# A change to a kernel

A Trainium2 kernel in Tile for eight cores. Each change is traced through the code before it is run; then its result is given, and at the end why.

## The inputs

From the reference program:

~~~python
D_MODEL = 2048
BATCH = 1
SEQ = 256
DEPTH = 1
MIX_WIDTH = D_MODEL
GDN_WIDTH = MIX_WIDTH // 2
POOL_WIDTH = MIX_WIDTH - GDN_WIDTH
GDN_HEAD_DIM = 128
GDN_HEADS = GDN_WIDTH // GDN_HEAD_DIM
CONV_K = 4
CHUNK = 64
POOL_WINDOWS = (2, 4, 8, 16)
POOL_GROUPS = len(POOL_WINDOWS)
POOL_GROUP_DIM = POOL_WIDTH // POOL_GROUPS
MEM_LEN = 256
XATTN_HEADS = 4
XATTN_HEAD_DIM = D_MODEL // XATTN_HEADS
D_FF = 4 * D_MODEL
IN_COLS = 4 * GDN_WIDTH + 2 * GDN_HEADS + POOL_WIDTH
DEEPNORM_ALPHA = (2.0 * DEPTH) ** 0.25
DEEPNORM_BETA = (8.0 * DEPTH) ** -0.25
LN_EPS = 1e-5
NORM_EPS = 1e-6
kernel_name = "hybrid_gdn_pool_deepnorm_layer"
~~~

The reference program's inputs, by name, type and shape, before any split over the cores:

~~~text
x: bfloat16 [1, 256, 2048]
mem: bfloat16 [1, 256, 2048]
w_in: bfloat16 [1, 2048, 5136]
conv_w: bfloat16 [1, 4, 3072]
a_log: bfloat16 [1, 8]
dt_bias: bfloat16 [1, 8]
gdn_norm_w: bfloat16 [1, 128]
pool_w: bfloat16 [1, 4, 256, 256]
pool_scale: bfloat16 [1, 1024]
w_out: bfloat16 [1, 2048, 2048]
ln1_g: bfloat16 [1, 2048]
ln1_b: bfloat16 [1, 2048]
xq_w: bfloat16 [1, 2048, 2048]
xk_w: bfloat16 [1, 2048, 2048]
xv_w: bfloat16 [1, 2048, 2048]
xo_w: bfloat16 [1, 2048, 2048]
ln2_g: bfloat16 [1, 2048]
ln2_b: bfloat16 [1, 2048]
w_up: bfloat16 [1, 2048, 8192]
w_down: bfloat16 [1, 8192, 2048]
ln3_g: bfloat16 [1, 2048]
ln3_b: bfloat16 [1, 2048]
~~~

## The kernel

This version passes the check below. Parts that the changes do not touch are left out, as marked.

~~~python
import math
import numpy as np
import ml_dtypes
import concourse.bass as bass
from concourse import mybir
from concourse.libnrt import PhysicalAddress, get_dma_mask_from_physical, logical_to_physical_core_id
BF = mybir.dt.bfloat16
F32 = mybir.dt.float32
ACT = mybir.ActivationFunctionType
ALU = mybir.AluOpType
AX = mybir.AxisListType
ALPHA = 2.0 ** 0.25
# ... lines 13 to 42 left out
def _tables():
# ... lines 44 to 59 left out
    for k, nm in enumerate(("selm", "selv")):
# ... lines 61 to 68 left out
    band = np.zeros((8, 256, 256), np.float32)
# ... lines 70 to 76 left out
        band[k] = m / np.minimum(t[None, :] + 1, win) - np.eye(256)
    return tb, offs, tf, foffs, core, band.astype(ml_dtypes.bfloat16), np.eye(128).astype(ml_dtypes.bfloat16)
def kernel(tc, ins, outs):
# ... lines 80 to 83 left out
    tf_d = nc.inline_tensor(tf, name="tbl_f")
    core_d = nc.inline_tensor(core_np, name="tbl_core")
    band_d = nc.inline_tensor(band_np, name="tbl_band")
    pid = nc.sync.partition_id()
    pair = nc.s_assert_within(pid >> 1, 0, 3)
    par = nc.s_assert_within(pid & 1, 0, 1)
    parS = nc.s_assert_within(nc.scalar.partition_id() & 1, 0, 1)
    parV = nc.s_assert_within(nc.vector.partition_id() & 1, 0, 1)
    V, S, G, T = nc.vector, nc.scalar, nc.gpsimd, nc.tensor
    dma, gdma = nc.sync.dma_start, nc.gpsimd.dma_start
    ET = mybir.EngineType
    def copyS(out, in_, scale=1.0):
        return S.activation(out, in_, ACT.Identity, scale=scale)
    def copyV(out, in_):
        return V.tensor_copy(out, in_)
    def mm(out, lhsT, rhs, start=True, stop=True):
        return T.matmul(out, lhsT, rhs, start=start, stop=stop)
    def evac(n, out, in_):
        (copyS if n % 2 else copyV)(out, in_)
    def after(a, b):
        tc.add_manual_dep(a.ins, b.ins.name, mybir.DependencyInfo(mybir.DependencyClass.Sync, mybir.DependencyReason.DATA),
# ... lines 105 to 107 left out
    def pdma(w, **kw):
        d = dma(**kw)
        if len(paced) >= w:
            after(d, paced[-w])
        paced.append(d)
    def gate(ap):
        G.memset(ap, 0.0)
    units, posts = [], []
    def fill(n):
        while n > 0 and (units or posts):
            due = [q for q in posts if q[0] <= 0 or not units]
            if due:
                posts.remove(due[0])
                due[0][1]()
                continue
            units.pop(0)()
            for q in posts:
                q[0] -= 1
            n -= 1
# ... lines 127 to 129 left out
    def job(fns, post, lag=4):
        last = fns[-1]
        def tail():
            last()
            for n, p in enumerate(post if isinstance(post, list) else [post]):
                posts.append([p[0], p[1]] if isinstance(p, tuple) else [lag + 3 * n, p])
        units.extend(fns[:-1] + [tail])
    with tc.sbuf_pool(name="per", bufs=1) as per, tc.psum_pool(name="psF", bufs=4) as psF, \
# ... lines 138 to 140 left out
            return psF.tile([128, 512], F32, name=nm, tag="F")
        def bankC(nm):
            return psC.tile([128, 512], F32, name=nm, tag="C")
        def bankT(nm, f=False):
            return (psF if f else psC).tile([128, 1024], BF, name=nm, tag="F" if f else "C")
        identt = per.tile([128, 128], BF, name="identt")
        tbl = per.tile([128, tb.shape[1]], BF, name="tbl")
        tfl = per.tile([128, tf.shape[1]], F32, name="tfl")
        cor = per.tile([128, 18], F32, name="cor")
        ident = identt[:]
        def cb(k, p=128):
            o, n = offs[k]
            return tbl[0:p, o:o + n]
# ... lines 154 to 156 left out
        def bc(ap, n):
            return ap.unsqueeze(1).to_broadcast([128, n, 128])
# ... lines 159 to 169 left out
        epc = per.tile([128, 4], F32, name="epc")
# ... lines 171 to 173 left out
        E_L2, E_RMS, E_LN, E_ONE = range(4)
# ... lines 175 to 177 left out
        wout = per.tile([128, 16, 256], BF, name="wout", tag="w3")
        xo = per.tile([128, 16, 256], BF, name="xo", tag="w2")
        wq = [per.tile([128, 16, 256], BF, name=f"wq{a}", tag=f"w{a}") for a in range(2)]
        Ko = per.tile([128, 2, 256], BF, name="Ko")
        rx = {n: per.tile([128, 256], BF, name="rx_" + n) for n in "kvqz"}
        rx["K"] = per.tile([128, 2, 256], BF, name="rx_K")
        rx["p"] = per.tile([128, 2, 256], BF, name="rx_p")
        rx["b"] = per.tile([128, 4], F32, name="rx_b")
# ... lines 186 to 196 left out
        FG = [per.tile([128, 8, 256], BF, name=f"FG{j}") for j in range(2)]
        cols = per.tile([128, 128], F32, name="cols")
        xown = per.tile([128, 2, 256], BF, name="xown")
        lnr = per.tile([8, 4, 256], BF, name="lnr")
        shared = [Va, Mg, Mp, H1, S1, S2, PT, res] + H2 + rcv + FG + list(rx.values())
        cctx = tc.collective(replica_groups=GROUPS, shared_outs=[t[:] for t in shared], sems=len(shared))
        with cctx as cc:
            sem_of = {id(t): cc.sems[n] for n, t in enumerate(shared)}
            def bcast(dst, src, tile_, **pat):
                s = sem_of[id(tile_)]
                inc = cc.remote_dma_broadcast_einops(dst, src, remote_sem=s, **pat)
                cc.wait_inc(s, inc, acquire=[dst])
            def p2p(n, src):
                dst = rx[n]
                s = sem_of[id(dst)]
                for arm in tc.SwitchCoreId([ET.Pool], n=512):
# ... lines 213 to 216 left out
                    cc.remote_dma(dst[:], src, remote_sem=s, pid=pa.pnc, routing_id=pa.rid, dma_engine_mask=mask)
                cc.wait_inc(s, 16, acquire=[dst[:]])
            early = tc.sbuf_pool(name="early", bufs=1)
            ep = early.__enter__()
            wkt = {n: ep.tile([128, 8, 256], BF, name="w_" + n) for n in "kvqz"}
            wp = ep.tile([128, 8, 256], BF, name="wp")
            xT = ep.tile([128, 8, 256], BF, name="xT")
            xb = ep.tile([128, 2, 1024], BF, name="xb")
            xoN = ep.tile([128, 2, 256], BF, name="xoN")
            memT = ep.tile([128, 16, 256], BF, name="memT")
            xk = ep.tile([128, 16, 256], BF, name="xk")
            xv = ep.tile([128, 16, 256], BF, name="xv")
# ... lines 229 to 232 left out
            band = ep.tile([128, 2, 256], BF, name="band")
            pw = ep.tile([128, 2, 128], BF, name="pw")
            win = ins["w_in"][0]
            def wcols(start, n):
                return win[:, bass.ds(start, n)].rearrange("(j p) c -> p j c", p=128)
            def wload(t, nm, w=2):
                pdma(w, out=t, in_=ins[nm][0].rearrange("(j p) c -> p j c", p=128))
            sc1 = per.tile([128, 2], BF, name="sc1")
            G.memset(rows[:], 0.0)
            dma(out=identt[:], in_=id_d[:, :])
            for h in range(2):
                dma(out=xb[:, h, :], in_=ins["x"][0, h * 128:(h + 1) * 128, bass.ds(par * 1024, 1024)])
            dma(out=wba[:], in_=win[:, 4096:4112].rearrange("(j p) c -> p j c", p=128))
            for j in range(2):
                dma(out=wkt["k"][:, 4 * j:4 * j + 4, :], in_=win[j * 512:(j + 1) * 512, bass.ds(pair * 256 + 1024, 256)].rearrange("(j p) c -> p j c", p=128))
            dma(out=rowc[:], in_=ins["conv_w"][0].rearrange("k (s c) -> k s c", s=3)[:, :, bass.ds(pid * 128, 128)])
            dma(out=cor[:], in_=core_d[bass.ds(pid, 1), :, :].rearrange("o p c -> (o p) c"))
            gdma(out=sc1[:, 0:1], in_=ins["a_log"][0:1, :].partition_broadcast(128))
            gdma(out=sc1[:, 1:2], in_=ins["dt_bias"][0:1, :].partition_broadcast(128))
            gdma(out=rows[12:13, :], in_=ins["gdn_norm_w"][0:1, :])
# ... lines 253 to 258 stand in the diff
            for h in range(2):
                t = bankT("tr")
                for j in range(8):
# ... lines 262 to 268 stand in the diff
                mm(pps[n][:, w * 256:(w + 1) * 256], wkt[n][:, kt, w * 128:(w + 1) * 128], xT[:, kt, :], kt == 0, kt == 7)
            def send(n):
# ... lines 271 to 281 stand in the diff
                G.memset(pads[n][:, 0:3], 0.0)
            pba = bankC("pba")
            for h in range(2):
                for kt in range(8):
                    mm(pba[:, h * 16:(h + 1) * 16], xT[:, kt, h * 128:(h + 1) * 128], wba[:, kt, :], kt == 0, kt == 7)
            for kt in range(8):
                pj("k", 0, kt, bankC)
            for kt in range(8):
                pj("k", 1, kt, bankC)
            t = bankT("tr")
            T.transpose(t[:, 0:12], rowc[:], identt[0:12, 0:12])
            ba = ep.tile([128, 4, 8], F32, name="ba")
            bas = ep.tile([128, 8], F32, name="bas")
            for w, o in ((0, 10), (1, 0)):
                V.tensor_tensor(ba[:], pba[:, 0:32].rearrange("p (a b) -> p a b", b=8),
                                cor[:, o:o + 8].unsqueeze(1).to_broadcast([128, 4, 8]), ALU.mult)
                V.reduce_sum(bas[:, 4 * w:4 * w + 4], ba[:], AX.X)
# ... lines 299 to 321 stand in the diff
                return cols[:, n:n + 1]
            dg = ep.tile([128, 12, 128], BF, name="dg")
            def taps(s, E):
# ... lines 325 to 332 stand in the diff
                    pps[n] = pool("pc")
                mm(pps[n][:, 0:256], dg[:, 4 * s + j, :], pads[n][:, j:j + 256], j == 0, j == 3)
            ths = {}
            def silu(n, fin=None):
                def a():
                    ths[n] = ep.tile([128, 256], F32, name="th", tag="th", bufs=2)
                    S.activation(ths[n][:], pps[n][:, 0:256], ACT.Exp, scale=-1.0)
# ... lines 340 to 351 stand in the diff
            def norm(n, pool):
                ss = pool("ss")
                mm(ss[:, 0:256], cb("ones"), sqs[n][:])
                return ss
            def l2n(n, ss):
                rs = ep.tile([128, 256], F32, name="rs_" + n, tag="rs")
                powr(rs[:], ss[:, 0:256], E_L2, -0.5)
# ... lines 359 to 406 stand in the diff
            def ssq():
                state["ssq"] = norm("q", bankF)
            vb = ep.tile([128, 2, 128], BF, name="vb")
            def vtr():
                t = bankT("tr", True)
                for h in range(2):
                    T.transpose(t[:, h * 128:(h + 1) * 128], yy["v"][:, h * 128:(h + 1) * 128], ident)
                state["vt"] = t
            def vbs():
                for h in range(2):
                    V.tensor_scalar(vb[:, h, :], state["vt"][:, h * 128:(h + 1) * 128], beta[:, h:h + 1], None, ALU.mult)
            kdec = ep.tile([128, 128], BF, name="kdec")
            kbe = ep.tile([128, 128], BF, name="kbe")
            def ktr():
                t = bankT("tr", True)
                for h in range(2):
                    T.transpose(t[:, h * 128:(h + 1) * 128], kn[:, h * 128:(h + 1) * 128], ident)
                state["kt"] = t
            def kds():
                V.tensor_scalar(kdec[:], state["kt"][:, 0:128], ex2[:, 128:129], None, ALU.mult)
                V.tensor_scalar(kbe[:], state["kt"][:, 128:256], bes[:], None, ALU.mult)
            aT = ep.tile([128, 2, 128], BF, name="aT")
            qe = ep.tile([128, 128], BF, name="qe")
            def aqm():
                aq = bankF("aqp")
                for h in range(2):
                    hs = slice(h * 128, (h + 1) * 128)
                    mm(aq[:, hs], kn[:, hs], state["qn"][:, hs])
                state["aq"] = aq
            def aqs():
                V.scalar_tensor_tensor(aT[:], state["aq"][:, 0:256].rearrange("p (a b) -> p a b", a=2), sc, MB[:], ALU.mult, ALU.mult)
                V.tensor_tensor(qe[:], state["qn"][:, 128:256], qe_row[:], ALU.mult)
            zz = ep.tile([128, 256], BF, name="zz")
            def zpost():
                V.tensor_scalar(zz[:], yy["z"][:], col(12), None, ALU.mult)
            pt_ = ep.tile([128, 2, 256], BF, name="pt_")
            pld = ep.tile([128, 2, 256], BF, name="pld")
            mx = ep.tile([128, 256], BF, name="mx")
            def ppm(h, kt):
                if kt == 0 and h == 0:
                    state["pp"] = bankF("pp")
                mm(state["pp"][:, h * 256:(h + 1) * 256], xT[:, kt, h * 128:(h + 1) * 128], wp[:, kt, :], kt == 0, kt == 7)
            def psend():
                snd["p"] = ep.tile([128, 512], BF, name="snd_p")
# ... lines 451 to 457 stand in the diff
                    for h in range(2):
                        T.transpose(t[:, i * 256 + h * 128:i * 256 + (h + 1) * 128], xoN[:, h, i * 128:(i + 1) * 128], ident)
                state["xo"] = t
            def xop():
                copyV(xown[:].rearrange("p a b -> p (a b)"), state["xo"][:, 0:512])
            def bandm(ct, h):
                if ct == 0 and h == 0:
                    state["pq"] = bankF("pq")
                mm(state["pq"][:, ct * 256:(ct + 1) * 256], pt_[:, h, ct * 128:(ct + 1) * 128], band[:, h, :], h == 0, h == 1)
            def pwm(ct):
                if ct == 0:
                    state["pm"] = bankF("pm")
                mm(state["pm"][:, 0:256], pw[:, ct, :], pld[:, ct, :], ct == 0, ct == 1)
            def pmpost():
                S.activation(mx[:], state["pm"][:, 0:256], ACT.Identity, scale=col(13))
                bcast(Mp[:], mx[:], Mp, repeat="R p f -> S p R f")
            def mtr(b, h, j):
                if j == 0:
                    state["mt"] = bankT("tr", True)
                for e in range(2):
                    kt = b * 8 + j + e
                    T.transpose(state["mt"][:, (j + e) * 128:(j + e + 1) * 128], mb[:, h, kt * 128:(kt + 1) * 128], ident)
            def mtpost(b, h):
                t = state["mt"]
                return lambda: evac(1, memT[:, b * 8:(b + 1) * 8, h * 128:(h + 1) * 128], t[:].rearrange("p (j c) -> p j c", j=8))
            kvs = ep.tile([128, 2, 256], BF, name="kvs")
            def kvm(w, i, kt):
                if i == 0 and kt == 0:
                    state["pk", w] = bankF("pk")
                mm(state["pk", w][:, i * 256:(i + 1) * 256], (xk, xv)[w][:, kt, i * 128:(i + 1) * 128], memT[:, kt, :], kt == 0, kt == 15)
            def kvpost(w):
                if w == 0:
                    copyS(Ko[:].rearrange("p a b -> p (a b)"), state["pk", w][:])
                    p2p("K", Ko[:])
                    state["Ksent"] = True
                else:
                    copyS(kvs[:].rearrange("p a b -> p (a b)"), state["pk", w][:])
                    bcast(Va[:], kvs[:], Va, repeat="R p a f -> S p R a f")
            def memjob(b, h):
                us = [lambda j=j: mtr(b, h, j) for j in range(0, 8, 2)]
                def post():
                    t = state["mtb"].pop(0)[:].rearrange("p (j c) -> p j c", j=8)
                    for e in range(2):
                        evac(e, memT[:, b * 8 + e * 4:b * 8 + e * 4 + 4, h * 128:(h + 1) * 128], t[:, e * 4:e * 4 + 4])
                last = us[-1]
                def l2():
                    last()
                    state.setdefault("mtb", []).append(state["mt"])
# ... lines 506 to 511 stand in the diff
                T.transpose(t[:, 0:128], rows[:], ident)
# ... lines 513 to 537 stand in the diff
            for e, (m, c) in enumerate((("low", 0), ("tri", 1))):
                mm(p2[:, 128 + e:129 + e], cb(m), ghl[:, c:c + 1], True, False)
                mm(p2[:, 128 + e:129 + e], cb(m), ghl[:, 2 + c:3 + c], False, True)
            MB = ep.tile([128, 2, 128], BF, name="MB")
# ... lines 542 to 589 stand in the diff
                (copyV if h == 0 else copyS)(out, in_)
            FILL = 5
            for s in lv:
                nxt = ep.tile([128, 2, 2, 128], BF, name="XX", tag="XX", bufs=2)
                ypt = ep.tile([128, 2, 128], BF, name="Yt", tag="Yt", bufs=2)
                for h in range(2):
                    yp = bankC("yp")
# ... lines 597 to 602 stand in the diff
                    if s != 64:
                        mm(xp[:, 0:128], cur[h][:, 1, :], ypt[:, h, :])
                        mm(xp[:, 128:256], ypt[:, h, :], cur[h][:, 1, :])
                        cp(h, nxt[:, h].rearrange("p a b -> p (a b)"), xp[:, 0:256])
# ... lines 607 to 612 stand in the diff
                fill(1)
            fill(5)
            uw = bankC("uw")
            mm(uw[:, 0:128], cur[0][:, 1, :], vb[:, 0, :])
            mm(uw[:, 128:256], kbe[:], cur[1][:, 1, :])
            u1 = ep.tile([128, 128], BF, name="u1")
            nw2 = ep.tile([128, 128], BF, name="nw2")
            copyV(u1[:], uw[:, 0:128])
            copyS(nw2[:], uw[:, 128:256], scale=-1.0)
            fill(3)
            s1p = bankC("s1p")
            mm(s1p[:, 0:128], kdec[:], u1[:])
            s1 = ep.tile([128, 128], BF, name="s1")
            copyV(s1[:], s1p[:, 0:128])
            vnp = bankC("vnp")
            op = bankC("op")
            mm(vnp[:, 0:128], cur[1][:, 1, :], vb[:, 1, :], True, False)
            fill(3)
            mm(vnp[:, 0:128], nw2[:], s1[:], False, True)
            vn = ep.tile([128, 128], BF, name="vn")
            copyV(vn[:], vnp[:, 0:128])
            mm(op[:, 0:128], u1[:], aT[:, 0, :])
            mm(op[:, 128:256], s1[:], qe[:], True, False)
            fill(3)
            mm(op[:, 128:256], vn[:], aT[:, 1, :], False, True)
            osq = ep.tile([128, 256], BF, name="osq", tag="KK")
            S.activation(osq[:], op[:, 0:256], ACT.Square)
            ozz = ep.tile([128, 256], BF, name="ozz", tag="LT")
            V.tensor_tensor(ozz[:], op[:, 0:256], zz[:], ALU.mult)
            fill(3)
            msp = bankC("msp")
            mm(msp[:, 0:256], cb("mean128"), osq[:])
            rms = ep.tile([128, 256], F32, name="rms", tag="rs")
            powr(rms[:], msp[:, 0:256], E_RMS, -0.5)
# ... lines 647 to 656 stand in the diff
            src1 = per.tile([128, 8, 2, 130], BF, name="src1")
            sq1 = per.tile([128, 2, 256], BF, name="sq1")
            ph = [bankC("ph"), bankC("ph")]
            for i in range(2):
                for r in range(8):
                    mm(ph[i][:, 0:256], wout[:, 8 + r, i * 128:(i + 1) * 128], Mp[:, r, :], r == 0, False)
            copyV(src1[:, :, :, 128:130], cols[:, 16:20].rearrange("p (g i) -> p i g", g=2).unsqueeze(1).to_broadcast([128, 8, 2, 2]))
            def stats(hp_, sq, dst, nm):
                ps = bankC("st")
                for i in range(2):
                    mm(ps[0:2, 0:256], cb("e01")[:, 0:2], hp_[:, i, :], i == 0, False)
                    mm(ps[0:2, 0:256], cb("e01")[:, 2:4], sq[:, i, :], False, i == 1)
                st = per.tile([2, 512], BF, name=nm)
                copyV(st[:, 0:256], ps[0:2, 0:256])
                V.tensor_tensor(st[:, 256:512], ps[0:2, 0:256], st[:, 0:256], ALU.subtract)
                bcast(dst[:], st[:], dst, repeat="R p f -> S (R p) f")
            for i in range(2):
                for r in range(8):
                    mm(ph[i][:, 0:256], wout[:, r, i * 128:(i + 1) * 128], Mg[:, r, :], False, r == 7)
                V.scalar_tensor_tensor(h1p[:, i, :], xown[:, i, :], ALPHA, ph[i][:, 0:256], ALU.mult, ALU.add)
                S.activation(sq1[:, i, :], h1p[:, i, :], ACT.Square)
                V.tensor_scalar(src1[:, 0:2, i, 0:128], h1p[:, i, :].rearrange("p (t c) -> p t c", t=2), col(16 + i), None, ALU.mult)
            s1v = src1[:, :, :, 0:128]
            copyV(s1v[:, 2:4], s1v[:, 0:2])
            copyV(s1v[:, 4:6], s1v[:, 0:2])
            S.activation(s1v[:, 6:8], s1v[:, 0:2], ACT.Identity)
            bcast(H1[:].rearrange("p (r i) c -> p r (i c)", r=8), src1[:].rearrange("p s i c -> p s (i c)"), H1, rearrange="R p S f -> S p R f")
            gate(xo[0:1, 0, 0:1])
            wload(xo[:], "xo_w")
            fill(10)
# ... lines 687 to 689 left out
            latec = tc.sbuf_pool(name="late", bufs=1, reuse_waits="tile")
# ... lines 691 to 693 left out
            def ldup(j):
                pdma(2, out=wup[j][:], in_=ins["w_up"][0, :, j * 256:(j + 1) * 256].rearrange("(j p) c -> p j c", p=128))
            def lddn(j):
                wdn.append(per.tile([128, 8, 512], BF, name=f"wdn{j}", tag=f"w{(0, 1, 3, 2)[j]}"))
                pdma(2, out=wdn[j][:], in_=ins["w_down"][0, :, j * 512:(j + 1) * 512].rearrange("(j p) c -> p j c", p=128))
            ff = lp.tile([128, 8, 256], BF, name="ff")
            lnb = lp.tile([128, 4, 256], F32, name="lnb")
            gate(wup[0][0:1, 0, 0:1])
            for j in range(2):
                ldup(j)
            def um(hm, mt, ht):
                if mt == 0 and ht == 0:
                    state["u", hm] = bankF("pu")
                mm(state["u", hm][:, mt * 256:(mt + 1) * 256], Va[:, 2 * hm + ht // 2, ht % 2, mt * 128:(mt + 1) * 128],
                   xo[:, 4 * hm + ht, :], ht == 0, ht == 3)
            def upost(hm):
                return lambda: copyS(U[:, 2 * hm:2 * hm + 2, :].rearrange("p a b -> p (a b)"), state["u", hm][:])
# ... lines 711 to 713 left out
            def bstats(stt, nm):
                pb = bankC("pb")
                for e, k in enumerate(("selm", "selv")):
                    mm(pb[:, e * 256:(e + 1) * 256], cb(k, 16), stt[:, 0:256], True, False)
                    mm(pb[:, e * 256:(e + 1) * 256], cb(k, 16), stt[:, 256:512], False, True)
                m = lp.tile([128, 256], F32, name=nm + "m")
                v = lp.tile([128, 256], F32, name=nm + "v")
                V.tensor_scalar(m[:], pb[:, 0:256], -1.0, None, ALU.mult)
                V.tensor_tensor(v[:], m[:], m[:], ALU.mult)
                V.scalar_tensor_tensor(v[:], v[:], -1.0, pb[:, 256:512], ALU.mult, ALU.add)
                sd = lp.tile([128, 256], F32, name=nm + "s")
# ... lines 725 to 820 left out
            def residual():
                for th in range(2):
                    rv = res[:, th * 256:(th + 1) * 256]
                    jk = lp.tile([128, 256], F32, name="jk", tag="jk", bufs=2)
                    V.reduce_sum(resf[:, th, 0:1], rv, AX.X)
                    S.activation(jk[:], rv, ACT.Square, accum_out=resf[:, th, 1:2])
            def residual2():
                pr = bankC("pr")
                mm(pr[:, 0:4], cf("rowm"), resf[:].rearrange("p a b -> p (a b)"))
                copyV(rm[:].rearrange("p a b -> p (a b)"), pr[:, 0:4])
                for th in range(2):
                    V.tensor_tensor(rr[:, th, 0:1], rm[:, th, 0:1], rm[:, th, 0:1], ALU.mult)
                    V.tensor_tensor(rr[:, th, 1:2], rm[:, th, 1:2], rr[:, th, 0:1], ALU.subtract)
# ... lines 834 to 836 left out
                    G.tensor_scalar(r[:], res[:, th * 256:(th + 1) * 256], rm[:, th, 0:1], rr[:, th, 2:3], ALU.subtract, ALU.mult)
                    G.tensor_tensor(r[:], r[:], lnb[:, 0, :], ALU.mult)
                    G.tensor_tensor(r[:], r[:], lnb[:, 1, :], ALU.add)
                    G.tensor_scalar(r[:], r[:], ALPHA, None, ALU.mult)
            for f in range(8):
                pu = (bankF if f % 2 else bankC)("pup")
# ... lines 843 to 847 left out
                gw = lp.tile([128, 2], F32, name="gw", tag="gw", bufs=3)
                copyS(gw[:], pu[:, 256:258])
                ta = lp.tile([128, 256], F32, name="ta", tag="ta", bufs=3)
                V.scalar_tensor_tensor(ta[:], sd2[:], gw[:, 1:2], pu[:, 0:256], ALU.mult, ALU.add)
                V.scalar_tensor_tensor(ta[:], nm2[:], gw[:, 0:1], ta[:], ALU.mult, ALU.add)
# ... lines 853 to 857 left out
            def down(th, cbk):
                n = th * 4 + cbk
                pd = (bankF if n % 2 else bankC)("pd")
                for f in range(8):
                    mm(pd[:], ff[:, f, th * 128:(th + 1) * 128], wdn[cbk][:, f, :], f == 0, f == 7)
                sd = lp.tile([128, 512], BF, name="sd", tag="sd", bufs=4)
                evac(n, sd[:], pd[:])
                bcast(rcv[n][:], sd[:], rcv[n], rearrange="R (S p) f -> S (R p) f")
# ... lines 866 to 868 left out
            fin = [lp.tile([128, 256], BF, name=f"fin{th}") for th in range(2)]
            pz = [None, None]
            def red(th, cbk):
                if cbk == 0:
                    pz[th] = bankC("pz")
# ... lines 874 to 877 left out
            def lnA(th):
                V.scalar_tensor_tensor(y[th][:], pz[th][:, 0:256], rr[:, th, 3:4], r2[th][:], ALU.mult, ALU.add, accum_out=ys[th][:, 0:1])
                jk = lp.tile([128, 256], F32, name="jk", tag="jk", bufs=2)
                S.activation(jk[:], y[th][:], ACT.Square, accum_out=ys[th][:, 1:2])
                V.tensor_tensor(yg[th][:], y[th][:], lnb[:, 2, :], ALU.mult)
            def lnB(th):
                pr = bankC("pr2")
                a = ys[th]
                mm(pr[:, 0:2], cf("rowm"), a[:, 0:2])
                copyV(a[:, 2:4], pr[:, 0:2])
                V.tensor_tensor(a[:, 4:5], a[:, 2:3], a[:, 2:3], ALU.mult)
                V.tensor_tensor(a[:, 5:6], a[:, 3:4], a[:, 4:5], ALU.subtract)
                powr(a[:, 6:7], a[:, 5:6], E_LN, -0.5)
                V.tensor_scalar(a[:, 7:8], a[:, 6:7], a[:, 2:3], -1.0, ALU.mult, ALU.mult)
# ... lines 892 to 902 stand in the diff
            down(1, 1)
            for cbk in range(4):
                red(0, cbk)
            lnA(0)
            down(1, 2)
            lnB(0)
            down(1, 3)
            gather(0)
# ... lines 911 to 918 left out
~~~

## The check

Each version is built for the chip and then run in the instruction-level simulator with its race detector on. The run must end, and the outputs must be finite and agree with the reference within bounds. A version can fail by a data race, a semaphore race, a deadlock, NaN or inf, wrong values, a read of memory that it has not written, or a refusal by the build. The simulator fills memory that was never written with NaN and refuses most reads of bytes that still belong to an earlier tile. Tile gives a tile its slot at its first write; tiles of one tag take their slots in the order in which the code first writes them, while other ready work may be reordered; a deadlock over slots is found when the kernel is built.

## Change 1, to the kernel above

~~~diff
--- before.py
+++ after.py
@@ -253,6 +253,7 @@
             gdma(out=rows[13:14, :], in_=ins["pool_scale"][0:1, :])
             for n, nm in enumerate(("ln1_g", "ln1_b")):
                 gdma(out=rows[16 + 2 * n:18 + 2 * n, :], in_=ins[nm][0].rearrange("(a b) -> a b", b=128))
+            dma(out=wkt["v"][:], in_=wcols(pair * 256 + 2048, 256))
             dma(out=tbl[:], in_=tb_d[:, :])
             for n, nm in enumerate(("ln2_g", "ln2_b")):
                 dma(out=rows[20 + 2 * n:22 + 2 * n, :], in_=ins[nm][0, bass.ds(pid * 256, 256)].rearrange("(a b) -> a b", b=128))
@@ -262,7 +263,7 @@
                     T.transpose(t[:, j * 128:(j + 1) * 128], xb[:, h, j * 128:(j + 1) * 128], ident)
                 for b in range(2):
                     evac(b, xT[:, b * 4:(b + 1) * 4, h * 128:(h + 1) * 128], t[:, b * 512:(b + 1) * 512].rearrange("p (j c) -> p j c", j=4))
-            yy, pads, pps, sqs, snd = {}, {}, {}, {}, {}
+            yy, pads, pps, sqs, snd, own_ = {}, {}, {}, {}, {}, {}
             def pj(n, w, kt, pool=bankF):
                 if kt == 0 and w == 0:
                     pps[n] = pool("pj")
@@ -271,11 +272,14 @@
                 snd[n] = ep.tile([128, 256], BF, name="snd_" + n, tag="snd" + str("kvqz".index(n) % 2))
                 copyS(snd[n][:], pps[n][:, bass.ds(256 - parS * 256, 256)])
                 p2p(n, snd[n][:])
+                if n != "k":
+                    own_[n] = ep.tile([128, 256], BF, name="own_" + n)
+                    copyS(own_[n][:], pps[n][:, bass.ds(parS * 256, 256)])
             def padc(n):
-                V.tensor_tensor(pads[n][:, 3:259], pps[n][:, bass.ds(parV * 256, 256)], rx[n][:], ALU.add)
+                V.tensor_tensor(pads[n][:, 3:259], pps[n][:, bass.ds(parV * 256, 256)] if n == "k" else own_[n][:], rx[n][:], ALU.add)
             def zadd():
                 zsum = ep.tile([128, 256], BF, name="zsum")
-                V.tensor_tensor(zsum[:], pps["z"][:, bass.ds(parV * 256, 256)], rx["z"][:], ALU.add)
+                V.tensor_tensor(zsum[:], own_["z"][:], rx["z"][:], ALU.add)
                 pps["z"] = zsum
             for n in "kvq":
                 pads[n] = ep.tile([128, 259], BF, name="pad_" + n)
@@ -299,23 +303,28 @@
             p2p("b", bas[:, 0:4])
             copyS(colc[:], t[:, 0:12])
             send("k")
-            gate(wkt["v"][0:1, 0, 0:1])
-            pdma(3, out=wkt["v"][:], in_=wcols(pair * 256 + 2048, 256))
-            pdma(3, out=wkt["q"][:], in_=wcols(pair * 256, 256))
-            pdma(3, out=wkt["z"][:], in_=wcols(pair * 256 + 3072, 256))
-            pdma(3, out=wp[:], in_=wcols(pair * 256 + 4112, 256))
+            dma(out=band[:], in_=band_d[bass.ds(pid, 1), :, :].rearrange("o (h p) c -> p (o h) c", p=128))
+            dma(out=tfl[:], in_=tf_d[:, :])
+            gate(wp[0:1, 0, 0:1])
+            pdma(2, out=wp[:], in_=wcols(pair * 256 + 4112, 256))
+            pdma(2, out=wkt["q"][:], in_=wcols(pair * 256, 256))
+            pdma(2, out=wkt["z"][:], in_=wcols(pair * 256 + 3072, 256))
             mb = ep.tile([128, 2, 2048], BF, name="mb")
+            pdma(2, out=pw[:], in_=ins["pool_w"][0, 0].rearrange("(j p) c -> p j c", p=128))
             for h in range(2):
-                pdma(3, out=mb[:, h, :], in_=ins["mem"][0, h * 128:(h + 1) * 128, :])
-            wload(xk[:], "xk_w", 3)
-            pdma(3, out=tfl[:], in_=tf_d[:, :])
+                pdma(2, out=mb[:, h, :], in_=ins["mem"][0, h * 128:(h + 1) * 128, :])
+            def wload2(t, nm):
+                for e in range(2):
+                    pdma(2, out=t[:, 8 * e:8 * e + 8, :], in_=ins[nm][0, e * 1024:(e + 1) * 1024, :].rearrange("(j p) c -> p j c", p=128))
+            wload2(xk, "xk_w")
+            pdma(2, out=xoN[:], in_=ins["x"][0][:, bass.ds(pid * 256, 256)].rearrange("(h p) c -> p h c", p=128))
+            wload2(wout, "w_out")
+            wload2(xv, "xv_w")
+            for a, o in enumerate((par * 256, 256 - par * 256)):
+                for e in range(2):
+                    pdma(2, out=wq[a][:, 8 * e:8 * e + 8, :], in_=ins["xq_w"][0, e * 1024:(e + 1) * 1024, bass.ds(o, 256)].rearrange("(j p) c -> p j c", p=128))
             for n, nm in enumerate(("ln2_g", "ln2_b", "ln3_g", "ln3_b")):
-                pdma(3, out=lnr[:, n, :], in_=ins[nm][0].rearrange("(a b) -> a b", a=8))
-            pdma(3, out=band[:], in_=band_d[bass.ds(pid, 1), :, :].rearrange("o (h p) c -> p (o h) c", p=128))
-            pdma(3, out=pw[:], in_=ins["pool_w"][0, 0].rearrange("(j p) c -> p j c", p=128))
-            pdma(3, out=xoN[:], in_=ins["x"][0][:, bass.ds(pid * 256, 256)].rearrange("(h p) c -> p h c", p=128))
-            wload(wout[:], "w_out", 2)
-            wload(xv[:], "xv_w", 2)
+                pdma(2, out=lnr[:, n, :], in_=ins[nm][0].rearrange("(a b) -> a b", a=8))
             sc1f = ep.tile([128, 2], F32, name="sc1f")
             copyS(sc1f[:], sc1[:])
             def col(n):
@@ -325,8 +334,13 @@
                 for j in range(4):
                     E.tensor_scalar(dg[:, 4 * s + j, :], ident, colc[:, 3 * j + s:3 * j + s + 1], None, ALU.mult)
             taps(1, V)
-            taps(2, V)
+            sc1e = ep.tile([128, 1], F32, name="sc1e")
+            S.activation(sc1e[:], sc1f[:, 0:1], ACT.Exp)
             V.tensor_tensor(bas[:, 4:8], bas[:, 4:8], rx["b"][:], ALU.add)
+            bav = bas[:, 4:8].rearrange("p (h c) -> p c h", c=2)
+            spu = ep.tile([128, 6], F32, name="spu")
+            V.tensor_scalar(spu[:, 0:2], bav[:, 1, :], sc1f[:, 1:2], None, ALU.add)
+            V.scalar_tensor_tensor(spu[:, 2:4], spu[:, 0:2], -1.0, spu[:, 0:2], ALU.mult, ALU.min)
             padc("k")
             def cv(n, s, j, pool=bankF):
                 if j == 0:
@@ -340,12 +354,16 @@
                 def b():
                     S.activation(ths[n][:], ths[n][:], ACT.Ln, bias=epc[:, E_ONE:E_ONE + 1])
                 def c():
-                    S.activation(ths[n][:], ths[n][:], ACT.Exp, scale=-1.0)
                     yy[n] = ep.tile([128, 256], BF, name="y_" + n)
+                    if n == "k":
+                        V.tensor_scalar(ths[n][:], ths[n][:], 1.0, None, ALU.add)
+                        V.reciprocal(ths[n][:], ths[n][:])
+                    else:
+                        S.activation(ths[n][:], ths[n][:], ACT.Exp, scale=-1.0)
                     V.tensor_tensor(yy[n][:], pps[n][:, 0:256], ths[n][:], ALU.mult)
                     if fin:
                         fin()
-                return [a, b, c]
+                return [a, c] if n == "k" else [a, b, c]
             def square(n):
                 sqs[n] = ep.tile([128, 256], BF, name="sq_" + n, tag="sq")
                 V.tensor_tensor(sqs[n][:], yy[n][:], yy[n][:], ALU.mult)
@@ -359,48 +377,6 @@
                 o = ep.tile([128, 256], BF, name="n_" + n)
                 V.tensor_tensor(o[:], yy[n][:], rs[:], ALU.mult)
                 return o
-            ks = silu("k")
-            for j in range(4):
-                cv("k", 1, j, bankC)
-            ks[0]()
-            ks[1]()
-            bav = bas[:, 4:8].rearrange("p (h c) -> p c h", c=2)
-            sp = ep.tile([128, 2], F32, name="sp")
-            spu = ep.tile([128, 6], F32, name="spu")
-            V.tensor_scalar(spu[:, 0:2], bav[:, 1, :], sc1f[:, 1:2], None, ALU.add)
-            V.tensor_scalar(spu[:, 2:4], spu[:, 0:2], -1.0, None, ALU.mult)
-            V.tensor_tensor(spu[:, 2:4], spu[:, 0:2], spu[:, 2:4], ALU.min)
-            ea = ep.tile([128, 1], F32, name="ea")
-            beta = ep.tile([128, 2], F32, name="beta")
-            S.activation(ea[:], sc1f[:, 0:1], ACT.Exp)
-            S.activation(beta[:], bav[:, 0, :], ACT.Exp, scale=-1.0)
-            S.activation(spu[:, 4:6], spu[:, 2:4], ACT.Exp)
-            S.activation(spu[:, 4:6], spu[:, 4:6], ACT.Ln, bias=epc[:, E_ONE:E_ONE + 1])
-            nbeta = ep.tile([128, 2], F32, name="nbeta")
-            V.tensor_scalar(beta[:], beta[:], 1.0, None, ALU.add)
-            V.reciprocal(beta[:], beta[:])
-            V.tensor_scalar(nbeta[:], beta[:], -1.0, None, ALU.mult)
-            V.scalar_tensor_tensor(sp[:], spu[:, 0:2], 0.0, spu[:, 4:6], ALU.max, ALU.add)
-            graw = ep.tile([128, 2], F32, name="graw")
-            V.tensor_scalar(graw[:], sp[:], ea[:], -1.0, ALU.mult, ALU.mult)
-            ks[2]()
-            square("k")
-            ghl = ep.tile([128, 4], BF, name="ghl")
-            copyV(ghl[:, 0:2], graw[:])
-            V.tensor_tensor(ghl[:, 2:4], graw[:], ghl[:, 0:2], ALU.subtract)
-            gN = ep.tile([128, 4, 128], BF, name="gN", tag="gN")
-            V.tensor_tensor(gN[:], bc(cb("low"), 4), ghl[:].unsqueeze(2).to_broadcast([128, 4, 128]), ALU.mult)
-            dB = ep.tile([128, 2, 128], BF, name="dB")
-            for h in range(2):
-                V.tensor_scalar(dB[:, h, :], ident, nbeta[:, h:h + 1], None, ALU.mult)
-            eg = ep.tile([128, 4], F32, name="eg")
-            S.activation(eg[:, 0:2], graw[:], ACT.Exp)
-            V.tensor_tensor(eg[:, 2:4], eg[:, 0:2], nbeta[:], ALU.mult)
-            MC = ep.tile([128, 2, 128], BF, name="MC")
-            gB = ep.tile([128, 2, 128], BF, name="gB")
-            for h in range(2):
-                V.tensor_scalar(MC[:, h, :], cb("m1"), eg[:, 2 + h:3 + h], None, ALU.mult)
-            G.tensor_tensor(gB[:], bc(cb("ones"), 2), ghl[:].rearrange("p (l h) -> p l h", h=2)[:, :, 1:2].to_broadcast([128, 2, 128]), ALU.mult)
             kp, state = {}, {}
             def setq():
                 state["qn"] = l2n("q", state["ssq"])
@@ -451,7 +427,7 @@
                 copyS(snd["p"][:], state["pp"][:])
                 p2p("p", snd["p"][:].rearrange("p (a b) -> p a b", a=2))
             def padd():
-                V.tensor_tensor(pt_[:].rearrange("p a b -> p (a b)"), state["pp"][:], rx["p"][:].rearrange("p a b -> p (a b)"), ALU.add)
+                V.tensor_tensor(pt_[:].rearrange("p a b -> p (a b)"), snd["p"][:], rx["p"][:].rearrange("p a b -> p (a b)"), ALU.add)
             def xot():
                 t = bankT("tr", True)
                 for i in range(2):
@@ -506,6 +482,9 @@
                 job(us[:-1] + [l2], post, 2)
             kvu = [[lambda w=w, i=i, kt=kt: kvm(w, i, kt) for i in range(2) for kt in range(16)] for w in range(2)]
             def pjob(n, fin):
+                if n == "p":
+                    job([lambda h=h, kt=kt: ppm(h, kt) for h in range(2) for kt in range(8)], [(3, psend), (29, padd)])
+                    return
                 job([lambda w=w, kt=kt: pj(n, w, kt) for w in range(2) for kt in range(8)], [(3, lambda: send(n))] + fin)
             def rtr():
                 t = bankT("tr", True)
@@ -513,25 +492,76 @@
                 state["rows"] = t
             def rcp():
                 copyS(cols[:], state["rows"][:, 0:128])
+            beta = ep.tile([128, 2], F32, name="beta")
+            nbeta = ep.tile([128, 2], F32, name="nbeta")
+            graw = ep.tile([128, 2], F32, name="graw")
+            S.activation(spu[:, 4:6], spu[:, 2:4], ACT.Exp)
+            S.activation(beta[:], bav[:, 0, :], ACT.Exp, scale=-1.0)
+            S.activation(spu[:, 4:6], spu[:, 4:6], ACT.Ln, bias=epc[:, E_ONE:E_ONE + 1])
+            V.scalar_tensor_tensor(spu[:, 0:2], spu[:, 0:2], 0.0, spu[:, 4:6], ALU.max, ALU.add)
+            V.tensor_scalar(graw[:], spu[:, 0:2], sc1e[:], -1.0, ALU.mult, ALU.mult)
             zs = silu("z", zpost)
-            pjob("v", [(14, lambda: padc("v"))])
-            job([rtr], rcp)
-            pjob("q", [(20, lambda: padc("q"))])
-            pjob("z", [(20, zadd), (24, zs[0]), (27, zs[1]), (30, zs[2])])
+            units.extend([lambda w=w, kt=kt: pj("v", w, kt) for w in range(2) for kt in range(8)])
+            fill(8)
+            ks = silu("k")
+            for j in range(4):
+                cv("k", 1, j, bankC)
+            ks[0]()
+            fill(8)
+            ghl = ep.tile([128, 4], BF, name="ghl")
+            copyV(ghl[:, 0:2], graw[:])
+            V.tensor_tensor(ghl[:, 2:4], graw[:], ghl[:, 0:2], ALU.subtract)
+            V.tensor_scalar(beta[:], beta[:], 1.0, None, ALU.add)
+            V.reciprocal(beta[:], beta[:])
+            V.tensor_scalar(nbeta[:], beta[:], -1.0, None, ALU.mult)
+            ks[1]()
+            square("k")
+            ss = norm("k", bankC)
+            posts.append([4, lambda: send("v")])
+            posts.append([30, lambda: padc("v")])
+            units.append(rtr)
+            posts.append([4, rcp])
+            posts.append([16, lambda: taps(2, V)])
+            pjob("p", None)
+            pjob("q", [(26, lambda: padc("q"))])
+            pjob("z", [(26, zadd), (30, zs[0]), (33, zs[1]), (36, zs[2])])
             job([lambda j=j: cv("v", 2, j) for j in range(4)], silu("v"))
-            fill(8)
-            ss = norm("k", bankC)
+            gN = ep.tile([128, 4, 128], BF, name="gN", tag="gN")
+            V.tensor_tensor(gN[:], bc(cb("low"), 4), ghl[:].unsqueeze(2).to_broadcast([128, 4, 128]), ALU.mult)
             kn = l2n("k", ss)
+            dB = ep.tile([128, 2, 128], BF, name="dB")
+            for h in range(2):
+                V.tensor_scalar(dB[:, h, :], ident, nbeta[:, h:h + 1], None, ALU.mult)
+            gB = ep.tile([128, 2, 128], BF, name="gB")
+            G.tensor_tensor(gB[:], bc(cb("ones"), 2), ghl[:].rearrange("p (l h) -> p l h", h=2)[:, :, 1:2].to_broadcast([128, 2, 128]), ALU.mult)
+            eg = ep.tile([128, 4], F32, name="eg")
+            S.activation(eg[:, 0:2], graw[:], ACT.Exp)
             p1 = bankC("p1")
             for h in range(2):
                 mm(p1[:, h * 128:(h + 1) * 128], gN[:, h, :], cb("tri"), True, False)
                 mm(p1[:, h * 128:(h + 1) * 128], gN[:, 2 + h, :], cb("tri"), False, True)
+            KKp = bankC("KKp")
+            for h in range(2):
+                hs = slice(h * 128, (h + 1) * 128)
+                mm(KKp[:, hs], kn[:, hs], kn[:, hs])
             mm(p1[:, 256:512], cb("ones"), dB[:].rearrange("p a b -> p (a b)"))
             ex1 = ep.tile([128, 2, 128], BF, name="ex1")
             S.activation(ex1[:].rearrange("p a b -> p (a b)"), p1[:, 0:256], ACT.Exp)
+            V.tensor_tensor(eg[:, 2:4], eg[:, 0:2], nbeta[:], ALU.mult)
+            MC = ep.tile([128, 2, 128], BF, name="MC")
+            for h in range(2):
+                V.tensor_scalar(MC[:, h, :], cb("m1"), eg[:, 2 + h:3 + h], None, ALU.mult)
+            XX = ep.tile([128, 2, 2, 128], BF, name="XX0", tag="XX", bufs=2)
+            tmpx = ep.tile([128, 2, 2, 128], BF, name="tmpx", tag="gN")
+            V.tensor_tensor(tmpx[:, :, 0, :], KKp[:, 0:256].rearrange("p (a b) -> p a b", a=2), MC[:], ALU.mult)
             MA = ep.tile([128, 2, 128], BF, name="MA")
             V.tensor_tensor(MA[:].rearrange("p a b -> p (a b)"), ex1[:].rearrange("p a b -> p (a b)"), p1[:, 256:512], ALU.mult)
+            LT = ep.tile([128, 2, 128], BF, name="LT", tag="LT")
+            V.tensor_tensor(LT[:].rearrange("p a b -> p (a b)"), KKp[:, 0:256], MA[:].rearrange("p a b -> p (a b)"), ALU.mult)
+            V.tensor_tensor(tmpx[:, :, 1, :], LT[:], bc(cb("mt1"), 2), ALU.mult)
+            V.tensor_tensor(XX[:].rearrange("p a b c -> p (a b) c"), tmpx[:].rearrange("p a b c -> p (a b) c"), bc(ident, 4), ALU.add)
             sc = 128.0 ** -0.5
+            fill(6)
             p2 = bankC("p2")
             mm(p2[:, 0:128], gB[:, 0, :], cb("tri"), True, False)
             mm(p2[:, 0:128], gB[:, 1, :], cb("tri"), False, True)
@@ -542,48 +572,36 @@
             bes = ep.tile([128, 1], F32, name="bes")
             qe_row = ep.tile([128, 128], BF, name="qe_row")
             ex2 = ep.tile([128, 130], F32, name="ex2")
-            G.tensor_tensor(MB[:], ex1[:], bc(cb("tri"), 2), ALU.mult)
-            fill(6)
-            KKp = bankC("KKp")
-            for h in range(2):
-                hs = slice(h * 128, (h + 1) * 128)
-                mm(KKp[:, hs], kn[:, hs], kn[:, hs])
-            KK = ep.tile([128, 2, 128], BF, name="KK", tag="KK")
-            taps(0, V)
-            copyV(KK[:].rearrange("p a b -> p (a b)"), KKp[:, 0:256])
-            LT = ep.tile([128, 2, 128], BF, name="LT", tag="LT")
-            V.tensor_tensor(LT[:], KK[:], MA[:], ALU.mult)
-            XX = ep.tile([128, 2, 2, 128], BF, name="XX0", tag="XX", bufs=2)
-            tmpx = ep.tile([128, 2, 2, 128], BF, name="tmpx", tag="gN")
-            V.tensor_tensor(tmpx[:, :, 0, :], KK[:], MC[:], ALU.mult)
-            V.tensor_tensor(tmpx[:, :, 1, :], LT[:], bc(cb("mt1"), 2), ALU.mult)
-            V.tensor_tensor(XX[:].rearrange("p a b c -> p (a b) c"), tmpx[:].rearrange("p a b c -> p (a b) c"), bc(ident, 4), ALU.add)
             lv = (2, 4, 8, 16, 32, 64)
             AT = {s: ep.tile([128, 2, 128], BF, name=f"AT{s}") for s in lv}
             def mkat(s):
-                if s in AT:
-                    (V if s < 8 else G).tensor_tensor(AT[s][:], LT[:], bc(cb(f"mt{s}"), 2), ALU.mult)
-            for s in lv:
-                mkat(s)
-            fill(12)
-            S.activation(ex2[:], p2[:, 0:130], ACT.Exp)
-            V.tensor_tensor(bes[:], beta[:, 1:2], ex2[:, 129:130], ALU.mult)
-            G.tensor_scalar(qe_row[:], ex2[:, 0:128], sc, None, ALU.mult)
+                V.tensor_tensor(AT[s][:], LT[:], bc(cb(f"mt{s}"), 2), ALU.mult)
+            mkat(2)
+            fill(6)
+            def gates2():
+                S.activation(ex2[:], p2[:, 0:130], ACT.Exp)
+                V.tensor_tensor(bes[:], beta[:, 1:2], ex2[:, 129:130], ALU.mult)
+                G.tensor_scalar(qe_row[:], ex2[:, 0:128], sc, None, ALU.mult)
+                G.tensor_tensor(MB[:], ex1[:], bc(cb("tri"), 2), ALU.mult)
             job([ktr], kds)
-            job([lambda j=j: cv("q", 0, j) for j in range(4)], silu("q", lambda: square("q")))
-            job([lambda h=h, kt=kt: ppm(h, kt) for h in range(2) for kt in range(8)], [(3, psend), (14, padd)])
-            job([vtr], vbs)
-            job([ssq], setq)
+            job([lambda ct=ct, h=h: bandm(ct, h) for ct in range(2) for h in range(2)],
+                lambda: copyS(pld[:].rearrange("p a b -> p (a b)"), state["pq"][:]))
             for b in range(2):
                 for h in range(2):
                     memjob(b, h)
-            job([aqm], aqs)
-            job([lambda ct=ct, h=h: bandm(ct, h) for ct in range(2) for h in range(2)],
-                lambda: copyS(pld[:].rearrange("p a b -> p (a b)"), state["pq"][:]))
-            job(kvu[0][:6], lambda: None)
-            job([lambda ct=ct: pwm(ct) for ct in range(2)], pmpost)
+                    if b + h == 0:
+                        job([lambda j=j: cv("q", 0, j) for j in range(4)], silu("q", lambda: square("q")))
+                    if b == 0 and h == 1:
+                        job([vtr], vbs)
+                    if b == 1 and h == 0:
+                        job([ssq], setq)
+                    if b == 1 and h == 1:
+                        job([aqm], aqs)
+                    if b == 0 and h == 1:
+                        job([lambda ct=ct: pwm(ct) for ct in range(2)], pmpost)
+            job(kvu[0][:8], lambda: None)
             job([xot], xop)
-            job(kvu[0][6:], lambda: kvpost(0))
+            job(kvu[0][8:], lambda: kvpost(0))
             job(kvu[1], lambda: kvpost(1))
             cur = [XX[:, 0], XX[:, 1]]
             def cp(h, out, in_):
@@ -597,6 +615,8 @@
                     mm(yp[:, 0:128], ident, ident, True, False)
                     mm(yp[:, 0:128], AT[s][:, h, :], cur[h][:, 0, :], False, True)
                     cp(h, ypt[:, h, :], yp[:, 0:128])
+                if s == 2:
+                    mkat(4)
                 fill(FILL)
                 for h in range(2):
                     xp = bankC("xp")
@@ -607,6 +627,15 @@
                     else:
                         mm(xp[:, 128:256], ypt[:, h, :], cur[h][:, 1, :])
                         cp(h, nxt[:, h, 1, :], xp[:, 128:256])
+                if s == 2:
+                    mkat(8)
+                    gates2()
+                elif s == 4:
+                    mkat(16)
+                    mkat(32)
+                elif s == 8:
+                    mkat(64)
+                    taps(0, V)
                 fill(FILL)
                 cur = [nxt[:, 0], nxt[:, 1]]
             while "qn" not in state or "aq" not in state:
@@ -647,10 +676,6 @@
             og = ep.tile([128, 256], BF, name="og")
             V.tensor_tensor(og[:], ozz[:], rms[:], ALU.mult)
             bcast(Mg[:], og[:], Mg, repeat="R p f -> S p R f")
-            for a, o in enumerate((par * 256, 256 - par * 256)):
-                if a == 1:
-                    gate(wq[1][0:1, 0, 0:1])
-                pdma(2, out=wq[a][:], in_=ins["xq_w"][0][:, bass.ds(o, 256)].rearrange("(j p) c -> p j c", p=128))
             while "Ksent" not in state:
                 fill(1)
             h1p = per.tile([128, 2, 256], BF, name="h1p")
@@ -892,11 +917,9 @@
                 V.scalar_tensor_tensor(y[th][:], lnb[:, 2, :], a[:, 7:8], lnb[:, 3, :], ALU.mult, ALU.add)
                 V.scalar_tensor_tensor(fin[th][:], yg[th][:], a[:, 6:7], y[th][:], ALU.mult, ALU.add)
             def gather(th):
-                bcast(FG[th][:], fin[th][:], FG[th], repeat="R p f -> S p R f")
+                bcast(FG[th][:], fin[th][:], FG[th], repeat="R (s p) f -> S (R p) s f", sizes={"s": 8})
             def store(th):
-                for s8 in range(8):
-                    ov = outs[0][0, th * 128:(th + 1) * 128, s8 * 256:(s8 + 1) * 256].rearrange("(r p) f -> p r f", p=16)
-                    dma(out=ov, in_=FG[th][16 * s8:16 * s8 + 16, :, :])
+                dma(out=outs[0][0, th * 128:(th + 1) * 128, :], in_=FG[th][:].rearrange("p s f -> p (s f)"))
             for cbk in range(4):
                 down(0, cbk)
             down(1, 0)
~~~

### Trace

1. The hunks in order.
 - `wkt["v"]` loads early by plain `dma`, ungated.
 - `own_` dict added. `send` copies the core's own PSUM half to SBUF, and `padc`/`zadd` read it, except for k.
 - Load block reordered: gate moved to `wp`, `xk`/`wout`/`xv` in two halves, and `wq` (tags w0, w1) loaded here.
 - `taps(2, V)` removed from its place; `sc1e` and `spu` computed earlier.
 - `silu("k")` uses a Vector reciprocal and has two stages.
 - The gate block (`beta`, `graw`, `ghl`, `gN`, `dB`, `eg`, `MC`, `gB`) is removed and re-added later; `sp`, `ea`, `KK` disappear.
 - `padd` reads `snd["p"]`.
 - Work queue, `post` lags, `KKp`, `LT`, `XX`, `mkat`, `gates2` and `taps(0, V)` move.
 - Old `wq` loads removed.
 - `gather`/`store` use a new layout of `FG`.

2. Load shapes. `t[:, 8 * e:8 * e + 8, :]` takes 8 blocks, and rows `e * 1024:(e + 1) * 1024` are 8×128. With e=0,1 all 16 blocks are covered. The `wq` halves cover 2048 rows likewise, from column `o` in {0,256}. `wcols` is defined above the early v load. Tags w0 and w1 are later taken by `wdn0` and `wdn1`, whose writes still follow the `wq` writes in code order. Whether a left-out line uses those tags earlier is not printed.

3. Own halves. `send` picks `256 - parS * 256` for the peer and `parS * 256` for itself, both Scalar reads of a 512-column bank with a Scalar register. For parity 0 the own half is 0:256, for parity 1 it is 256:512, the same as the old `parV * 256`. Both copies come before `cv` replaces `pps[n]`. `padd` may use `snd["p"]` because it is a whole copy of `pp`; its readers are the outgoing DMA and Vector, so there is no write conflict. The extra bf16 rounding is of the size already present in the received half.

4. Gate values. `spu[:, 2:4] = min(-x, x)`, then Exp, Ln(1+·), then `max(x,0)` plus that: a stable softplus. `graw` multiplies by `sc1e = exp(a_log)` and by -1. `beta` becomes 1/(1+exp(-b)) before `nbeta`, and both come before `dB` and `eg[:, 2:4]`. `sc1f` is copied before `sc1e`. For k, `ths` = exp(-x), plus 1, reciprocal: the sigmoid. The removed tiles have no printed reader left; `osq` keeps tag KK by itself.

5. Can a queued unit or post read something not yet written in code order? The 16 v units are consumed by two `fill(8)` calls. Numbering then restarts: u1 `rtr`, u2-17 p, u18-33 q, u34-49 z, u50-53 `cv("v")`. A post of lag L from a tail at unit T runs before T+L; directly appended lags of 4, 16 and 30 run before u5, u17 and u31.
 - v: send u5, taps u17, `padc` u31, conv u50. In order.
 - p: tail u17, `psend` u20, `padd` u46.
 - q: tail u33, send u36, `padc` u59.
 - z: tail u49, send u52, `zadd` u75, silu stages u79, u82, u85.
 - silu v: tail u53, stages u57, u60, u63.

6. The second set of jobs. u54 `ktr` (`kds` before u58); u55-58 `bandm` (copy before u62; `pt_` ready at u46); u59-62 first memory job; u63-66 `cv("q")`; u67-70 second memory job; u71 `vtr` (`yy["v"]` at u63); u72-73 `pwm` (`pld` at u62); u74-77 third; u78 `ssq` (square q before u76); u79-82 fourth; u83 `aqm` (`setq` before u82); u84-91 first `kvm` units. The last memory job's copy has lag 2 from u82, so it runs before u84, and `memT` is complete for u84.

7. The fills against these numbers. Before the loop, `fill(6)` twice reaches u12. With FILL=5: s=2 ends at u22, s=4 at u32, s=8 at u42, s=16 at u52, s=32 at u62, s=64 at u72. `gates2` is issued after u17, and its first consumer `kds` is at u58; `aqs` at u87 also follows `MB` and `qe_row`. `taps(0, V)` is issued after u37, before the q convolution at u63. The suspicion of an early read closes on both.

8. After the loop. The `while` on qn/aq advances to u83, `fill(5)` to u88, running `zpost` at u85 and `aqs` at u87. So `vb`, `kbe`, `kdec`, `aT`, `qe` and `zz` are written before `uw`, `s1p`, `op` and `ozz`. `xop` (u92 tail, lag 4) is before u96; `while "Ksent"` runs past it to u120. `h1p` then has `xown`.

9. AT order: 2 before the loop, 4 inside s=2, 8 at its end, 16 and 32 after s=4, 64 after s=8. Every `AT[s]` precedes its matmul. `LT` is live throughout; `ozz` takes its tag later.

10. Slots. `tmpx` shares tag gN with `gN`, whose last reads are the first `p1` matmuls; they do not depend on `tmpx`. `p2` now keeps a C bank during s=2 while two `yp` and two `xp` pass. Each of those is evacuated by a `cp` that does not need `gates2`, and `gates2` needs only `p2`, `beta`, `ex1` and `tbl`. No cycle forms with the printed tiles. F banks lose their long-lived holders, because `own_` and `snd["p"]` free them without a remote wait. `th` (2 slots) goes k, v, q, z, and no stage waits on a later one.

11. Operand rules. The `LT` and first `tmpx` products read one PSUM tensor (`KKp`) and one SBUF tensor; `MA` reads `p1` and `ex1`. The Trainium skill's PSUM page allows at most one PSUM tensor input to a Vector instruction, which holds. GpSimd in `gates2` reads only `ex2`, `ex1` and `tbl`, all SBUF.

12. `p1` bank. The two accumulating pairs finish before `mm(p1[:, 256:512], …)` starts. A start clears written-bits across the bank, but no open group remains; `KKp` lies in another bank. `p2` is unchanged in its grouping.

13. Final gather. Old: core R put `fin[p]` at `FG[p, R]`, and the store sent partition 16·s8+p, slot r, to row 16r+p, columns from 256·s8. New: `"R (s p) f -> S (R p) s f"` with s=8 gives p=16, so `FG[16R+p, s]` holds `fin[16s+p]`. The store writes row 16R+p, columns 256s+f: the same map. For R=7, p=15, s=7 both give row 127, columns 1792-2047. The 8 senders × 16 partitions fill all of `FG`, and `wait_inc(s, inc, …)` uses the count returned.

14. Does the split of the source partitions mis-address? The Trainium skill's DMA page warns that an SBUF-side pattern stepping whole partitions in a later dim goes wrong. Here `s` steps 16 partitions in the source. The printed line gives only the einops pattern; how it is cut into transfers is not printed, so no fault is shown, but a risk remains.

15. Weighing. Every printed read finds its writer, the lags fit the fill counts, and the layouts agree. The riskiest access is the gather's partition split, followed by `kds` reading `ex2`; the latter is closed by `gates2()` at u17 against u58, the former only in its index map. The forecast is a pass, with the gather as the main doubt.

Verdict before the run: it passes the check (chance of passing: 66 in 100).

### Result

The version passed the check.

## Why change 1 passed

A near version deadlocked:

~~~text
concourse.bass_interp.DeadlockException: Deadlock detected!
Tile pq_3709 (needed by I-3710, InstMatmult from kernel.py::100) is waiting for a slot of tag 'F' of pool 'psF' (bufs=4); all of that tag's slots are held by pc_3175, pj_2046, pj_2610, tr_3706.
If the tiles on a line above must be live at the same time, raise bufs= for their tag or give some of them another tag.
Core 0, ins I-3711, InstMatmult from kernel.py::100 deadlocked waiting for instruction I-3710, InstMatmult from kernel.py::100 to start in instruction I-3711
Core 0, ins I-3714, InstMatmult from kernel.py::100 deadlocked waiting for instruction I-3711, InstMatmult from kernel.py::100 to start in instruction I-3714
[cut]
~~~

From that version to this one:

~~~diff
--- before.py
+++ after.py
@@ -264,5 +264,5 @@
                 for b in range(2):
                     evac(b, xT[:, b * 4:(b + 1) * 4, h * 128:(h + 1) * 128], t[:, b * 512:(b + 1) * 512].rearrange("p (j c) -> p j c", j=4))
-            yy, pads, pps, sqs, snd = {}, {}, {}, {}, {}
+            yy, pads, pps, sqs, snd, own_ = {}, {}, {}, {}, {}, {}
             def pj(n, w, kt, pool=bankF):
                 if kt == 0 and w == 0:
@@ -273,9 +273,12 @@
                 copyS(snd[n][:], pps[n][:, bass.ds(256 - parS * 256, 256)])
                 p2p(n, snd[n][:])
+                if n != "k":
+                    own_[n] = ep.tile([128, 256], BF, name="own_" + n)
+                    copyS(own_[n][:], pps[n][:, bass.ds(parS * 256, 256)])
             def padc(n):
-                V.tensor_tensor(pads[n][:, 3:259], pps[n][:, bass.ds(parV * 256, 256)], rx[n][:], ALU.add)
+                V.tensor_tensor(pads[n][:, 3:259], pps[n][:, bass.ds(parV * 256, 256)] if n == "k" else own_[n][:], rx[n][:], ALU.add)
             def zadd():
                 zsum = ep.tile([128, 256], BF, name="zsum")
-                V.tensor_tensor(zsum[:], pps["z"][:, bass.ds(parV * 256, 256)], rx["z"][:], ALU.add)
+                V.tensor_tensor(zsum[:], own_["z"][:], rx["z"][:], ALU.add)
                 pps["z"] = zsum
             for n in "kvq":
@@ -425,5 +428,5 @@
                 p2p("p", snd["p"][:].rearrange("p (a b) -> p a b", a=2))
             def padd():
-                V.tensor_tensor(pt_[:].rearrange("p a b -> p (a b)"), state["pp"][:], rx["p"][:].rearrange("p a b -> p (a b)"), ALU.add)
+                V.tensor_tensor(pt_[:].rearrange("p a b -> p (a b)"), snd["p"][:], rx["p"][:].rearrange("p a b -> p (a b)"), ALU.add)
             def xot():
                 t = bankT("tr", True)
@@ -597,6 +600,7 @@
                     if b == 0 and h == 1:
                         job([lambda ct=ct: pwm(ct) for ct in range(2)], pmpost)
-            job(kvu[0], lambda: kvpost(0))
+            job(kvu[0][:8], lambda: None)
             job([xot], xop)
+            job(kvu[0][8:], lambda: kvpost(0))
             job(kvu[1], lambda: kvpost(1))
             cur = [XX[:, 0], XX[:, 1]]
~~~

The place most likely to break is `psF`, built with `bufs=4`. In the near version a `pj` bank stayed live until `padc` or `zadd` read it.

The counting from the printed lags goes like this. The first `bandm` unit, u55, writes `pq`. At that point q's `pj` was held until `padc("q")` before u59, and z's until `zadd` before u75. The v convolution's `pc` was held until its last silu stage before u63, and `ktr`'s `tr` until `kds` before u58. That is four banks with a fifth wanted, and the message's holders match: `pc_3175`, `pj_2046`, `pj_2610`, `tr_3706`. That the two `pj` are q and z is likely, since v's `padc` comes before its `pc`.

Every release was issued after the `pq` matmul. The nearest, `kds`, likely stands on Vector behind a `cp` of that level's `xp`, which needs later matmuls.

Here `copyS(own_[n][:], pps[n][:, bass.ds(parS * 256, 256)])` empties the bank inside `send`: q's before u36, z's before u52. At u55 only `pc` and `tr` remain, so `pq` is the third bank. The slot count comes from the message, the lifetimes from the code.

On a chip. No chip run of this version is shown, and a pass in the simulator leaves that open.

The trace in hindsight. The forecast was right. Step 10 decided it: "`own_` and `snd["p"]` free them without a remote wait". It did not count the live F banks at u55, which is the count that matters, and it joined `snd["p"]` to the cure although no `pp` stands among the message's holders; `padd` ran before u46 in any case. The lags and unit numbers of steps 5 to 8 recount correctly. Step 14's doubt about the split of `fin` is settled for the simulator only. Step 2 left the w0 and w1 tags partly to left-out lines, and step 10 argued over C banks whose `bufs` is not printed; the pass closes both for this build.

To carry over. When queued work with lags is reordered, list at each first write of a pool tag the tiles whose last read is issued later, and compare the count with `bufs`; copying a PSUM half out at `send` shortens that list.
